# A change to a kernel

A Trainium2 kernel in raw Bass for eight cores. Each change is traced through the code before it is run; then its result is given, and at the end why.

## The inputs

From the reference program:

~~~python
D_MODEL = 2048
BATCH = 8
SEQ = 2048
DEPTH = 1
MEM_LEN = 256
CONV_WIDTH = D_MODEL // 4
CONV_GROUPS = 8
CONV_K = 3
DIFF_WIDTH = D_MODEL // 2
DIFF_VDIM = 128
DIFF_HALF = 64
DIFF_HEADS = DIFF_WIDTH // DIFF_VDIM
MEM_WIDTH = D_MODEL // 4
MEM_HEADS = 4
MEM_HEAD_DIM = MEM_WIDTH // MEM_HEADS
MIX_WIDTH = CONV_WIDTH + DIFF_WIDTH + MEM_WIDTH
IN_SPLITS = [CONV_WIDTH, CONV_WIDTH, CONV_WIDTH,
             DIFF_WIDTH, DIFF_WIDTH, DIFF_WIDTH, MEM_WIDTH]
IN_WIDTH = sum(IN_SPLITS)
ROT_DIM = DIFF_HALF // 4
ROPE_THETA = 500000.0
FFN_HIDDEN = -(-(8 * D_MODEL) // (3 * 256)) * 256
Q_BLOCK = 128
EPS = 1e-6
kernel_name = "hybrid_conv_diffattn_memxattn_layer"
def setup_inputs(seed: int = 0) -> dict:
    key = jax.random.key(seed)
    ks = jax.random.split(key, 26)
    f32 = jnp.float32
    L, D = DEPTH, D_MODEL
    def nrm(k, shape, scale):
        return jax.random.normal(k, shape, f32) * scale
    def gain(k, shape):
        return 1.0 + 0.05 * jax.random.normal(k, shape, f32)
    x = jax.random.normal(ks[0], (BATCH, SEQ, D), f32)
    mem = jax.random.normal(ks[1], (BATCH, MEM_LEN, D), f32)
    offsets = jax.random.randint(ks[2], (BATCH, 1), 0, 4096, dtype=jnp.int32)
    positions = offsets + jnp.arange(SEQ, dtype=jnp.int32)[None, :]
    return {
        "x": x,
        "mem": mem,
        "positions": positions,
        "g_mix": gain(ks[3], (L, D)),
        "g_mem": gain(ks[4], (L, D)),
        "w_in": nrm(ks[5], (L, D, IN_WIDTH), D ** -0.5),
        "conv_w": nrm(ks[6], (L, CONV_K, CONV_WIDTH), CONV_K ** -0.5),
        "g_conv_out": gain(ks[7], (L, CONV_WIDTH)),
        "g_dq": gain(ks[8], (L, DIFF_HALF)),
        "g_dk": gain(ks[9], (L, DIFF_HALF)),
        "lam_q1": nrm(ks[10], (L, DIFF_HALF), 0.1),
        "lam_k1": nrm(ks[11], (L, DIFF_HALF), 0.1),
        "lam_q2": nrm(ks[12], (L, DIFF_HALF), 0.1),
        "lam_k2": nrm(ks[13], (L, DIFF_HALF), 0.1),
        "g_sub": gain(ks[14], (L, DIFF_VDIM)),
        "w_mem_kv": nrm(ks[15], (L, D, 2 * MEM_WIDTH), D ** -0.5),
        "g_mq": gain(ks[16], (L, MEM_HEAD_DIM)),
        "g_mk": gain(ks[17], (L, MEM_HEAD_DIM)),
        "g_mem_out": gain(ks[18], (L, MEM_WIDTH)),
        "w_o": nrm(ks[19], (L, MIX_WIDTH, D), MIX_WIDTH ** -0.5),
        "g_ffn": gain(ks[20], (L, D)),
        "w_gate": nrm(ks[21], (L, D, FFN_HIDDEN), D ** -0.5),
        "w_up": nrm(ks[22], (L, D, FFN_HIDDEN), D ** -0.5),
        "w_down": nrm(ks[23], (L, FFN_HIDDEN, D), FFN_HIDDEN ** -0.5),
    }
~~~

## The kernel

This version passes the check below. Parts that the changes do not touch are left out, as marked.

~~~python
import contextlib
import itertools
import numpy as np
import concourse.bass as bass
import concourse.mybir as mybir
from concourse.bass_utils import run_bass_kernel_spmd
F32 = mybir.dt.float32
BF16 = mybir.dt.bfloat16
I32 = mybir.dt.int32
AF = mybir.ActivationFunctionType
ALU = mybir.AluOpType
AX = mybir.AxisListType
ENGS = ("pe", "act", "dve", "pool", "sp")
S = 2048
D = 2048
NT = 16
KC = 16
HID = 5632
NHC = 44
NU = 4
UC = 11
# ... lines 22 to 28 stand in the diff
    def __init__(self, name, alone=False):
        self.name = name
        self.w = None
        self.r = {}
        self.alone = alone
class Op:
    __slots__ = ("eng", "fn", "waits", "signal", "tick", "dma", "pos")
    def __init__(self, eng, fn):
        self.eng = eng
        self.fn = fn
        self.waits = []
        self.signal = False
        self.tick = None
        self.dma = None
        self.pos = None
class Prog:
    def __init__(self, nc):
        self.nc = nc
        self.streams = {e: [] for e in ENGS}
        self.waited = {e: {} for e in ENGS}
        self.dma_count = {}
        self.final_tokens = []
    def _add_wait(self, o, eng, t):
        wd = self.waited[eng]
        if t[0] == "c":
            if t[1] == eng and eng == "pe":
                return
            if wd.get(t[1], -1) >= t[2]:
                return
            wd[t[1]] = t[2]
            self.streams[t[1]][t[2]].signal = True
            o.waits.append(t)
        else:
            if wd.get(("d", t[1]), -1) >= t[2]:
# ... lines 63 to 100 left out
    def settle(self, eng, bufs):
        o = Op(eng, None)
        o.pos = len(self.streams[eng])
        for b in bufs:
            if b.w is not None:
                self._add_wait(o, eng, b.w)
            for t in b.r.values():
                self._add_wait(o, eng, t)
        self.streams[eng].append(o)
    def emit(self):
        nc = self.nc
        fin_waits = list(self.final_tokens)
# ... lines 113 to 121 left out
        with contextlib.ExitStack() as es:
# ... lines 123 to 126 left out
            def run(ename, eng):
# ... lines 128 to 140 left out
                if ename == "sp":
# ... lines 142 to 159 left out
            def _(eng):
                run("sp", eng)
# ... lines 162 to 165 left out
        mult = 2 if dtype in (F32, I32) else 1
# ... lines 167 to 172 left out
class SlotPool:
    def __init__(self, P, name, slots, loads):
        self.P = P
        self.name = name
        self.slots = slots
        self.bufs = [Buf("%s%d" % (name, i)) for i in range(len(slots))]
        self.loads = loads
        self.next = 0
        self.free = list(range(len(slots)))
        self.where = {}
        self.pump()
    def pump(self):
        while self.free and self.next < len(self.loads):
            si = self.free.pop(0)
            key, fn = self.loads[self.next]
            self.next += 1
            o_ap, i_ap = fn(self.slots[si])
            self.P.op("pool", lambda e, o_ap=o_ap, i_ap=i_ap: e.dma_start(out=o_ap, in_=i_ap),
                      writes=[self.bufs[si]], dma_key="%s%d" % (self.name, si))
            self.where[key] = si
    def get(self, key):
        si = self.where[key]
        return self.slots[si], self.bufs[si]
    def release(self, key):
        si = self.where.pop(key)
        self.free.append(si)
        self.pump()
GAP = -1.0
# ... lines 201 to 203 left out
def build():
# ... lines 205 to 217 left out
    with contextlib.ExitStack() as es:
        NAR = 106416
        arena_t = es.enter_context(nc.sbuf_tensor("arena", [128, NAR], BF16))
        ps = es.enter_context(nc.psum_tensor("ps", [128, 4096], F32))
        AR = Arena(arena_t[:, :], NAR)
        P = Prog(nc)
# ... lines 224 to 240 left out
        def run_due(force=False):
            i = 0
            while i < len(soon):
                if force or soon[i][0] <= tickno[0]:
                    soon.pop(i)[1]()
                    i = 0
                else:
                    i += 1
        def tick():
            tickno[0] += 1
            run_due()
        fbanks = [list(range(8))]
        def take():
            while not fbanks[0]:
                assert soon
                tick()
            return fbanks[0].pop(0)
        def give(b):
            fbanks[0].append(b)
# ... lines 260 to 293 left out
        bhT = [Buf("hT%d" % t) for t in range(NT)]
        NV = NT * 2 * 129
        QKTs, Vxs, setbase = [None, None], [None, None], [None, None]
        for s_ in (1, 0):
# ... lines 298 to 300 left out
            Vxs[s_] = AR.alloc(NV)[:, 0:NV].rearrange("p (t h d) -> p t h d", t=NT, h=2)
        bQs = [[Buf("Q%d_%d" % (s_, t)) for t in range(NT)] for s_ in range(2)]
        bVs = [[Buf("V%d_%d" % (s_, t)) for t in range(NT)] for s_ in range(2)]
# ... lines 304 to 309 left out
        bPT = [Buf("PT0"), Buf("PT1")]
# ... lines 311 to 320 left out
        brs = Buf("rs")
# ... lines 322 to 327 left out
        btts = [Buf("tt0")]
        bavss = [[Buf("av%d" % i) for i in range(4)] for _ in range(2)]
        bysb = [Buf("y0"), Buf("y1")]
        bmst = [Buf("mst0"), Buf("mst1")]
# ... lines 332 to 361 left out
        def xload(t):
            s_ = t % 3
            src = x_d[t * 128:(t + 1) * 128, :] if t < NT else mem_d[(t - NT) * 128:(t - NT + 1) * 128, :]
            P.op("sp", lambda e: e.dma_start(out=xs[s_], in_=src), writes=[bxs[s_]], dma_key="xs%d" % s_)
        def wl(blk, ui, k=16):
            n = 4096 // k
            P.op("pool", lambda e: e.dma_start(out=U[ui].rearrange("p (k n) -> p k n", k=k), in_=wmix_d[blk].rearrange("p (k n) -> p k n", k=k)),
                 writes=[bU[ui]], dma_key="w%d" % ui)
        xload(0)
        P.op("sp", lambda e: e.dma_start(out=posi, in_=pos_d), writes=[brope], dma_key="pos")
        P.op("sp", lambda e: e.dma_start(out=tmpc, in_=cst_d[:, NPC:NPC + 640]), writes=[btmpc], dma_key="cst1")
        P.op("sp", lambda e: e.dma_start(out=cst, in_=cst_d[:, 0:NPC]), writes=[bcst], dma_key="cst")
        xload(1)
        xload(2)
        for blk, ui in ((6, 0), (7, 1), (8, 2)):
            wl(blk, ui)
# ... lines 378 to 386 left out
        dve(lambda e: e.memset(Vxs[0][:, :, :, 128:129], 1.0), [], bVs[0])
# ... lines 388 to 419 left out
        def rsqrt_act(dst, src, n, reads, writes):
            act(lambda e: e.activation(out=dst, in_=src, func=AF.Ln, scale=1.0 / n, bias=epsb), list(reads) + [beps], writes)
# ... lines 422 to 426 left out
        def trans_rows(xb_, bxb_, g_fm, dstT, dcols, bdst):
            for g in range(2):
# ... lines 429 to 441 left out
                yield 8 * T128
# ... lines 443 to 446 left out
        def mm_group(out, lhs, rhs, nk, reads, bk, cost, step):
            for k0 in range(0, nk, step):
# ... lines 449 to 455 left out
                yield cost * (min(nk, k0 + step) - k0)
# ... lines 457 to 467 left out
        def head_norm(bk, si, gain, ng, nd, rope_t):
# ... lines 469 to 475 left out
            def h2():
                rsqrt_act(st8[:, 8:8 + ng], st8[:, 0:ng], float(nd), [bst8[si]], [bst8[si]])
                if rope_t is not None:
# ... lines 479 to 485 left out
                    pool(lambda e: e.tensor_tensor(out=a3.rearrange("p g (s f) -> p g s f", s=2), in0=t3[:, :, 0:16].rearrange("p g (s f) -> p g s f", s=2), in1=cb, op=ALU.mult), [btmp[si], brope, brs], [ba, brs])
                    pool(lambda e: e.tensor_tensor(out=b3[:, :, 0:8], in0=t3[:, :, 8:16], in1=sn, op=ALU.mult), [btmp[si], brope], [bb1])
                    pool(lambda e: e.tensor_tensor(out=b3[:, :, 8:16], in0=t3[:, :, 0:8], in1=sp_, op=ALU.mult), [btmp[si], brope], [bb2])
                    pool(lambda e: e.tensor_tensor(out=t3[:, :, 0:16], in0=a3, in1=b3, op=ALU.add), [ba, bb1, bb2], [btmp[si], brs])
# ... lines 490 to 492 left out
                                              in1=st8[:, 8:8 + ng].unsqueeze(2).to_broadcast([128, ng, nd]), op=ALU.mult), [btmp[si], bst8[si]], [bqb[si]])
                done.append(1)
            done = []
            after(1, h1)
            return done
        def mid_tr(keep=1):
            if len(pend_tr) > keep:
                f, rd = pend_tr.pop(0)
                while not rd:
                    tick()
                bk = take()
                f(bk, 0)
                give(bk)
                yield 4 * T128
        def proj_tile(hp, t, uqk, uv):
            s_ = hp % 2
            QKT, Vx = QKTs[s_], Vxs[s_]
            tsl = slice(t * 128, (t + 1) * 128)
            si = tcnt[0] % 2
            tcnt[0] += 1
            wq, wv = wpair(uqk), w16(uv)
            bk = take()
            mg = mm_group(bank(bk), lambda kc: hT[:, kc, tsl], lambda kc: wq[:, :, kc, :], 16, [bU[uqk], bU[uqk + 1], bhT[t]], bk, T512, 4)
            for _ in range(3):
                yield next(mg)
            yield from mid_tr()
            yield from mg
            rd = head_norm(bk, si, c_gqk, 8, 64, t)
            pend_tr.append((lambda b_, off: qk_tail(QKT[:, :, tsl], bQs[s_][t], si, b_, off), rd))
            bk = take()
            yield from mm_group(bank(bk, 256), lambda kc: hT[:, kc, tsl], lambda kc: wv[:, kc, :], 16, [bU[uv], bhT[t]], bk, T256, 8)
            act(lambda e: e.activation(out=Vx[:, t, :, 0:128], in_=bank(bk, 256).rearrange("p (h d) -> p h d", h=2), func=AF.Copy), [PB[bk]], [bVs[s_][t]])
            give(bk)
        def flush_tr():
            while pend_tr:
# ... lines 528 to 537 stand in the diff
        bcstg = [Buf("cstg0"), Buf("cstg1")]
        bssq = [Buf("ssq%d" % g) for g in range(4)]
        braw = [[Buf("raw%d_%d" % (j, g)) for g in range(4)] for j in range(4)]
        bmixd = [[Buf("mixd%d_%d" % (c, g)) for g in range(4)] for c in range(12)] + [[[Buf("mixd%d_%d" % (c, g)) for g in range(8)] for c in range(12, 13)][0]]
        mixT = hT
        bMT = [[Buf("mixT%d_%d" % (g, c)) for c in range(4)] for g in range(4)]
        pend_sq = [None]
        def mix_load(tg):
            P.settle("sp", bhT[4 * tg:4 * tg + 4])
            tsl = slice(tg * 512, (tg + 1) * 512)
            P.op("sp", lambda e: e.dma_start(out=mixT[:, 0:3, tsl], in_=raw_d[0:3, :, tsl].rearrange("c p t -> p c t")),
                 reads=[braw[k][tg] for k in range(3)], writes=[bMT[tg][0]], dma_key="mx0_%d" % tg)
            P.op("sp", lambda e: e.dma_start(out=mixT[:, 4:10, tsl], in_=mix_d[4:10, :, tsl].rearrange("c p t -> p c t")),
                 reads=[bmixd[k][tg] for k in range(4, 10)], writes=[bMT[tg][2]], dma_key="mx1_%d" % tg)
            P.op("sp", lambda e: e.dma_start(out=mixT[:, 12:16, tsl], in_=mix_d[12:16, :, tsl].rearrange("c p t -> p c t")),
                 reads=bmixd[12][2 * tg:2 * tg + 2], writes=[bMT[tg][3]], dma_key="mx2_%d" % tg)
        def conv_scale(tg):
            tsl = slice(tg * 512, (tg + 1) * 512)
            for j in range(4):
                b = bMT[tg][j // 3]
                dve(lambda e, j=j: e.scalar_tensor_tensor(out=mixT[:, j, tsl], in0=mixT[:, j, tsl], scalar=c_gconv[:, j:j + 1], in1=ssq[:, tg, :], op0=ALU.mult, op1=ALU.mult),
                    [b, bcst, bssq[tg]], [b])
        def conv_sq():
            if pend_sq[0] is not None:
                j, tg, i = pend_sq[0]
                pend_sq[0] = None
                bk = take()
                pe(lambda e: e.matmul(bank(bk), lhsT=onesb, rhs=sqc[i], start=True, stop=True), [bsqc[i], bones], [PB[bk]])
                if j == 0:
                    dve(lambda e: e.tensor_copy(ssq[:, tg, :], bank(bk)), [PB[bk]], [bssq[tg]])
                else:
                    dve(lambda e: e.tensor_tensor(out=ssq[:, tg, :], in0=bank(bk), in1=ssq[:, tg, :], op=ALU.add), [PB[bk], bssq[tg]], [bssq[tg]])
                give(bk)
                yield T512
# ... lines 572 to 575 left out
        def conv(j, ua, ub):
            wA, wB = w16(ua), w16(ub)
            for tg in range(4):
                tsl = slice(tg * 512, (tg + 1) * 512)
                rt = bhT[4 * tg:4 * tg + 4]
                i = tg % 2
                z = z2[i]
                zc = z[:, 16:528]
                c0 = 128 * (j % 2)
                bk = take()
                yield from mm_group(bank(bk), lambda kc: wA[:, kc, 0:128], lambda kc: hT[:, kc, tsl], 16, [bU[ua]] + rt, bk, T512, 4)
                act(lambda e, bk=bk: e.activation(out=uS, in_=bank(bk), func=AF.Copy), [PB[bk]], [buS])
                give(bk)
                bk = take()
                mg = mm_group(bank(bk), lambda kc: wA[:, kc, 128:256], lambda kc: hT[:, kc, tsl], 16, [bU[ua]] + rt, bk, T512, 4)
                yield next(mg)
                yield next(mg)
                yield from conv_sq()
                yield from mg
                if tg == 0:
                    pool(lambda e, z=z: e.memset(z[:, 0:16], 0.0), [], [bz2[i]])
                else:
                    dve(lambda e, z=z, zp=z2[1 - i]: e.tensor_copy(z[:, 14:16], zp[:, 526:528]), [bz2[1 - i]], [bz2[i]])
                dve(lambda e, bk=bk, zc=zc: e.tensor_tensor(out=zc, in0=bank(bk), in1=uS, op=ALU.mult), [PB[bk], buS], [bz2[i]])
                give(bk)
                dve(lambda e, zc=zc: e.tensor_scalar(out=y1, in0=zc, scalar1=c_convw[:, j, 2:3], scalar2=None, op0=ALU.mult), [bz2[i], bcst], [by1])
                dve(lambda e, z=z: e.scalar_tensor_tensor(out=y1, in0=z[:, 15:527], scalar=c_convw[:, j, 1:2], in1=y1, op0=ALU.mult, op1=ALU.add), [bz2[i], bcst, by1], [by1])
                dve(lambda e, z=z: e.scalar_tensor_tensor(out=y1, in0=z[:, 14:526], scalar=c_convw[:, j, 0:1], in1=y1, op0=ALU.mult, op1=ALU.add), [bz2[i], bcst, by1], [by1])
                bk = take()
                yield from mm_group(bank(bk), lambda kc: wB[:, kc, c0:c0 + 128], lambda kc: hT[:, kc, tsl], 16, [bU[ub]] + rt, bk, T512, 4)
                dve(lambda e, bk=bk: e.tensor_tensor(out=y1, in0=bank(bk), in1=y1, op=ALU.mult), [PB[bk], by1], [by1])
                give(bk)
                def c1(i=i, tsl=tsl, tg=tg):
                    act(lambda e: e.activation(out=sqc[i], in_=y1, func=AF.Square), [by1], [bsqc[i]])
                    if j < 3:
                        pool(lambda e: e.tensor_copy(cstg[i], y1), [by1], [bcstg[i]])
                        P.op("sp", lambda e: e.dma_start(out=raw_d[j][:, tsl], in_=cstg[i]), reads=[bcstg[i]], writes=[braw[j][tg]], dma_key="raw%d" % i)
                    else:
                        P.settle("pool", bhT[4 * tg:4 * tg + 4])
                        pool(lambda e: e.tensor_copy(mixT[:, 3, tsl], y1), [by1], [bMT[tg][1]])
                        mix_load(tg)
                    pend_sq[0] = (j, tg, i)
                after(2, c1)
        def conv_flush():
            for _ in range(4):
                yield GAP
            yield from conv_sq()
        conv_bufs = bz2 + [buS, by1] + bsqc + bcstg + bssq
# ... lines 624 to 626 left out
        def attn(hp, mem=None):
            s_ = hp % 2
            QKT, Vx = QKTs[s_], Vxs[s_]
            steps = [(hh, g, s) for hh in range(2) for g in range(8) for s in range(g + 1)]
            def qk(i, hh, g, s):
# ... lines 632 to 641 left out
                pe(f, [bQs[s_][2 * g], bQs[s_][2 * g + 1], bQs[s_][2 * s], bQs[s_][2 * s + 1]], [PB[sp_], PB[sp_ + 1]])
            def pv(i, hh, g, s):
# ... lines 644 to 657 left out
                pe(f, [bPT[i % 2], bVs[s_][2 * s], bVs[s_][2 * s + 1]], [PB[4], PB[5]])
            def finish(h, gp, par):
                if not fbanks[0]:
# ... lines 661 to 670 left out
                pe(tr, [bysb[par], bsm], [PB[bk]])
# ... lines 672 to 674 left out
                else:
                    dve(lambda e: e.tensor_copy(out=mst[par], in_=pvb[:, 0:512]), [PB[bk]], [bmst[par]])
                    P.op("sp", lambda e: e.dma_start(out=mix_d[mo][:, tsl], in_=mst[par]), reads=[bmst[par]], writes=[bmixd[mo][gp]], dma_key="mst%d" % par)
                give(bk)
            def epilogue(hh, g):
                h = 2 * hp + hh
# ... lines 681 to 683 left out
                av, bavs = avs[par], bavss[par]
# ... lines 685 to 691 left out
                dve(lambda e: e.tensor_tensor(out=t4, in0=o4, in1=r4, op=ALU.mult), ab + [bs], [btts[0]])
                dve(lambda e: e.scalar_tensor_tensor(out=av[:, 256 * od:256 * od + 256].rearrange("p (q d) -> p q d", q=2), in0=t4[:, :, 1, :], scalar=neglam, in1=t4[:, :, 0, :], op0=ALU.mult, op1=ALU.add),
                    [btts[0], blam], bavs[2 * od:2 * od + 2])
                for qt in range(2):
                    n = 2 * od + qt
                    dve(lambda e, n=n: e.scalar_tensor_tensor(out=junk, in0=av[:, n * 128:(n + 1) * 128], scalar=1.0, in1=av[:, n * 128:(n + 1) * 128], op0=ALU.mult, op1=ALU.mult, accum_out=st[:, 4 + n:5 + n]),
                        [bavs[n]], [btts[0], bs])
                if od:
# ... lines 700 to 702 left out
                    after(5, lambda: pool(lambda e: e.tensor_tensor(out=ysb[par].rearrange("p (n c) -> p n c", n=4), in0=av.rearrange("p (n c) -> p n c", n=4),
                                                                    in1=c_gsub.unsqueeze(1).to_broadcast([128, 4, 128]), op=ALU.mult), bavs + [bcst], [bysb[par]]))
                    after(9, lambda: finish(h, gp, par))
            rest = list(range(len(steps)))
# ... lines 707 to 717 left out
            while cur is not None:
# ... lines 719 to 722 left out
                act(lambda e, src=src, dst=dst, scale=scale: e.activation(out=dst, in_=src, func=AF.Exp, scale=scale), [PB[sp_], PB[sp_ + 1]], [bPT[i % 2]])
                if diag:
                    dm = PT[i % 2].rearrange("p (b c) -> p b c", b=4)[:, :, 0:128]
                    dve(lambda e, dm=dm: e.tensor_tensor(out=dm, in0=dm, in1=masknb.unsqueeze(1).to_broadcast([128, 4, 128]), op=ALU.min), [bPT[i % 2], bsm], [bPT[i % 2]])
                cur = nxt(i + 1)
                yield wt
# ... lines 729 to 731 left out
                while cur is None and mem is not None and mem.left():
                    yield 1.0
                    cur = nxt(i + 1)
                i += 1
        def phase(att, fill, rate):
            credit = 0.0
            done = False
            used = left = 0.0
            for w in att:
                tick()
                credit = min(credit + w * rate, 3 * rate)
                while credit > 0 and not done:
                    c = next(fill, None)
                    if c is None:
                        done = True
                    elif c < 0:
                        break
                    else:
                        tick()
                        credit -= c
                        used += c
            for c in fill:
                tick()
                left += max(c, 0)
            LOG.append((rate, used, left, credit))
        def chain_(*gs):
            for g in gs:
                if callable(g):
                    g()
                else:
                    yield from g
# ... lines 763 to 770 left out
        for t in range(NT):
            drain(trans_rows(xb[t % 2], bxb[t % 2], c_gmix, hT, slice(t * 128, (t + 1) * 128), bhT[t]))
            if t + 2 < NT + 2:
                norm_rows(xs[(t + 2) % 3], bxs[(t + 2) % 3], xb[t % 2], bxb[t % 2], stx[t % 2], bstx[t % 2])
                if t + 5 < NT + 2:
# ... lines 776 to 780 left out
            if t == 8:
                wl(20, 3)
            if t == 10:
                wl(21, 4)
            if t > 0:
                drain(proj_tile(0, t - 1, 0, 2))
        drain(trans_rows(xb[0], bxb[0], c_gmem, memT, slice(0, 128), bmemT))
        drain(proj_tile(0, NT - 1, 0, 2))
        drain(trans_rows(xb[1], bxb[1], c_gmem, memT, slice(128, 256), bmemT))
        for i in range(3):
            wl(9 + i, i)
        drain(flush_tr())
        run_due(True)
        P.settle("dve", bxs + [btmpc, blam, brope] + bxb)
        dve(lambda e: e.memset(Vxs[1][:, :, :, 128:129], 1.0), [], bVs[1] + bQs[1] + conv_bufs[:-4] + btts + bavss[0] + bavss[1] + bysb + bmst)
        fbanks[0] = [6, 7]
        sqmK = sqc[0][:, 0:256]
        rimK = uS[:, 0:256]
        def mem_k():
            for hm in range(4):
                ui = 3 + hm // 2
                w = w16(ui)
                c0 = 128 * (hm % 2)
                bk = take()
                yield from mm_group(bank(bk, 256), lambda kc: w[:, kc, c0:c0 + 128], lambda kc: memT[:, kc, :], 16, [bU[ui], bmemT], bk, T256, 8)
                act(lambda e, bk=bk: e.activation(out=sqmK, in_=bank(bk, 256), func=AF.Square), [PB[bk]], [bsqc[0]])
                yield GAP
                pe(lambda e, bk=bk: e.matmul(bank(bk, 256, 256), lhsT=onesb, rhs=sqmK, start=True, stop=True), [bsqc[0], bones], [PB[bk]])
                rsqrt_act(rimK, bank(bk, 256, 256), 128.0, [PB[bk]], [buS])
                dve(lambda e, bk=bk, hm=hm: e.scalar_tensor_tensor(out=KmT[:, hm * 256:(hm + 1) * 256], in0=bank(bk, 256), scalar=c_gmk, in1=rimK, op0=ALU.mult, op1=ALU.mult),
                    [PB[bk], buS, bcst], [bKmT])
                give(bk)
        def mem_v():
            for mt in range(2):
                for half in range(2):
                    w = w16(3 + half)
                    bk = take()
# ... lines 818 to 825 stand in the diff
        ybm = [AR.alloc(2 * 512) for _ in range(2)]
        c_gmq = AR.alloc(512, F32)
        c_gmo = AR.alloc(512, F32)
        st5 = [AR.alloc(16, F32) for _ in range(2)]
        assert AR.off <= conv_end
        mem_bufs = [bmemT] + conv_bufs[:-4]
        bgm = Buf("gm")
        bQmT = [[Buf("QmT%d_%d" % (a, b)) for b in range(2)] for a in range(2)]
        bym = [Buf("ym0"), Buf("ym1")]
        bybm = [Buf("ybm0"), Buf("ybm1")]
        bst5 = [Buf("st50"), Buf("st51")]
        SCM = float(128.0 ** -0.5)
        def qm_tile(t):
            si = tcnt[0] % 2
            tcnt[0] += 1
            tsl = slice(t * 128, (t + 1) * 128)
            wq = wpair(3)
            bk = take()
            mg = mm_group(bank(bk), lambda kc: hT[:, kc, tsl], lambda kc: wq[:, :, kc, :], 16, [bU[3], bU[4], bhT[t]], bk, T512, 4)
            for _ in range(3):
                yield next(mg)
            yield from mid_tr()
            yield from mg
            rd = head_norm(bk, si, c_gmq, 4, 128, None)
            g, n = t // 2, t % 2
            def f(b_, off):
                qk_tail(QmT[g % 2][:, :, n * 128:(n + 1) * 128], bQmT[g % 2][n], si, b_, off)
                MA.got.append(t)
            pend_tr.append((f, rd))
        class MemAtt:
            def __init__(self):
                self.got = []
                self.d2 = []
                self.d3 = []
# ... lines 860 to 865 left out
            def step(self, i):
# ... lines 867 to 887 left out
                return (512, SCM, False, lambda: pe(pv, [bPT[i % 2], bVm], [PB[4], PB[5]]), lambda: self.end(g, p), 1.0)
            def end(self, g, p):
# ... lines 890 to 893 left out
                dve(lambda e: e.reciprocal(st[:, 0:4].rearrange("p (q m) -> p q m", q=2), acc[:, :, :, 128]), ab, [bs])
                dve(lambda e: e.tensor_tensor(out=y.rearrange("p (q h d) -> p q h d", q=2, h=4)[:, :, 2 * p:2 * p + 2, :], in0=acc[:, :, :, 0:128],
                                              in1=st[:, 0:4].rearrange("p (q m) -> p q m", q=2).unsqueeze(3).to_broadcast([128, 2, 2, 128]), op=ALU.mult), ab + [bs], [by])
                if p == 0:
                    return
                def m1():
                    if g >= 2 and g - 2 not in self.d3:
                        after(1, m1)
                        return
                    after(3, m2)
                    for n in range(2):
                        act(lambda e, n=n: e.activation(out=yb[:, n * 512:(n + 1) * 512], in_=y[:, n * 512:(n + 1) * 512], func=AF.Square, accum_out=st[:, 4 + n:5 + n]), [by], [byb, bs])
                    rsqrt_act(st[:, 8:10], st[:, 4:6], 512.0, [bs], [bs])
                def m2():
                    self.d2.append(g)
                    after(4, m3)
                    for n in range(2):
                        dve(lambda e, n=n: e.scalar_tensor_tensor(out=yb[:, n * 512:(n + 1) * 512], in0=y[:, n * 512:(n + 1) * 512], scalar=st[:, 8 + n:9 + n], in1=c_gmo, op0=ALU.mult, op1=ALU.mult), [by, bs, bgm], [byb])
                def m3():
                    if not fbanks[0]:
                        after(1, m3)
                        return
                    bk = take()
                    pvb = bankb(bk)
                    def tr(e):
                        ins = None
                        for hm in range(4):
                            for n in range(2):
                                ins = e.transpose(pvb[:, (2 * hm + n) * 128:(2 * hm + n + 1) * 128], yb[:, n * 512 + hm * 128:n * 512 + (hm + 1) * 128], identb)
                        return ins
                    pe(tr, [byb, bsm], [PB[bk]])
                    dve(lambda e: e.tensor_copy(yb, pvb), [PB[bk]], [byb])
                    give(bk)
                    P.op("sp", lambda e: e.dma_start(out=mix_d[12:16, :, g * 256:(g + 1) * 256].rearrange("h p t -> p h t"), in_=yb.rearrange("p (h t) -> p h t", h=4)), reads=[byb], writes=[bmixd[12][g]], dma_key="mm%d" % k)
# ... lines 928 to 947 stand in the diff
        NSET0 = setbase[0]
        wo_w = {}
        s0u = [arena_t[:, NSET0 + 4096 * i:NSET0 + 4096 * (i + 1)] for i in range(3)]
        bs0u = [Buf("s0u%d" % i) for i in range(3)]
        def wlo(blk, ap, buf, key):
            P.op("pool", lambda e: e.dma_start(out=ap.rearrange("p (k n) -> p k n", k=8), in_=wmix_d[blk].rearrange("p (k n) -> p k n", k=8)), writes=[buf], dma_key=key)
        def to_conv():
            for e_ in ("act", "dve", "pool", "sp"):
                P.settle(e_, [bgm, bmemT] + bym + bybm + bst5 + bQmT[0] + bQmT[1])
        def wo_early():
            P.settle("dve", bsq + btmp + bqb)
# ... lines 959 to 971 stand in the diff
        rows = [arena_t[:, o:o + 4096].bitcast(F32) for o in (conv_end - 2 * 4096, conv_end - 3 * 4096, conv_end - 4096)]
        xb2 = [arena_t[:, scr_base:scr_base + 2048], arena_t[:, att_base - 512:att_base + 1536]]
        assert conv_end - 3 * 4096 >= att_base + 1536
# ... lines 975 to 987 stand in the diff
            return (idx, fn)
        def dl(idx):
            def fn(slot):
                return (slot.rearrange("p (k n) -> p k n", k=UC), wd_d[idx].rearrange("p (k n) -> p k n", k=UC))
# ... lines 992 to 1001 stand in the diff
            tg = t // 4
            row, br = rows[t % 3], brow[t % 3]
            def lhs(c):
                if c in (10, 11):
                    return mix3[:, c - 10, tsl]
                return mixT[:, c, tsl]
            bk = take()
            (wa, ba), (wb, bb) = WO[24 + cg], WO[28 + cg]
            drain(mm_group(bank(bk), lhs, lambda c: (wa if c < 8 else wb)[:, c % 8, :], 16, [ba, bb] + bMT[tg] + [bmix3[0][tg], bmix3[1][tg]], bk, T512, 16))
            dve(lambda e: e.tensor_tensor(out=row[:, cg * 512:(cg + 1) * 512], in0=bank(bk), in1=row[:, cg * 512:(cg + 1) * 512], op=ALU.add), [PB[bk], br], [br])
            give(bk)
        def wo_end(t):
            tsl = slice(t * 128, (t + 1) * 128)
            row, br = rows[t % 3], brow[t % 3]
            if t + 2 < NT:
                if t == 0:
                    conv_scale(3)
                    P.settle("sp", bssq)
                rload(t + 2)
            P.op("sp", lambda e: e.dma_start(out=run_d[tsl, :], in_=row), reads=[br], writes=brun[t], dma_key="rst%d" % (t % 3))
            norm_rows(row, br, xb2[t % 2], bxb2[t % 2], stx[t % 2], bstx[t % 2])
# ... lines 1023 to 1031 stand in the diff
        for t in range(2, NT):
            for cg in range(4):
                wo_mm(t, cg)
                if cg == 1:
                    if t == 2:
                        wo_tr(0)
                    wo_tr(t - 1)
            wo_end(t)
        AR.off = setbase[0]
        actT = AR.alloc(UC * S).rearrange("p (c t) -> p c t", c=UC)
        dslots = [AR.alloc(UC * 512) for _ in range(2)]
        sg = [AR.alloc(1024) for _ in range(2)]
        NSTG = 16
        assert conv_end - 16 * 1024 >= AR.off
        AR.off = conv_end - 16 * 1024
        rtf_ = [AR.alloc(512, F32) for _ in range(NSTG)]
        bactT = [Buf("actT0"), Buf("actT1")]
# ... lines 1049 to 1055 stand in the diff
        P.settle("act", brow)
        DP = SlotPool(P, "dn", dslots, [dl(i) for i in range(16)])
        dcnt = [0]
        for u in range(NU):
            for ci in range(UC):
                hc = u * UC + ci
                sgw, bg = GP.get(2 * hc)
                suw, bu = GP.get(2 * hc + 1)
                wg, wu = sgw.rearrange("p (k n) -> p k n", k=16), suw.rearrange("p (k n) -> p k n", k=16)
                for tb in range(2):
                    set_ = (ci * 2 + tb) % 2
                    b0 = 4 * set_
                    def mm(e, wg=wg, wu=wu, tb=tb, b0=b0):
                        ins = None
                        for (w, bo_) in ((wg, b0), (wu, b0 + 2)):
                            for kc in range(KC):
                                for hf in range(2):
                                    tsl = slice(tb * 1024 + hf * 512, tb * 1024 + (hf + 1) * 512)
                                    ins = e.matmul(bank(bo_ + hf), lhsT=w[:, kc, :], rhs=hT[:, kc, tsl], start=(kc == 0), stop=(kc == KC - 1))
# ... lines 1075 to 1080 stand in the diff
                GP.release(2 * hc)
                GP.release(2 * hc + 1)
            dst_d = out_d if u == NU - 1 else run_d
            steps = [(cg, t) for cg in range(4) for t in range(NT)]
            PF = 11
            def load(i):
                cg_, t_ = steps[i]
                s_ = (dcnt[0] + i) % NSTG
                rows_ = slice(t_ * 128, (t_ + 1) * 128)
                P.op("act", lambda e, s_=s_, rows_=rows_, cg_=cg_: e.dma_start(out=rtf_[s_], in_=run_d[rows_, cg_ * 512:(cg_ + 1) * 512]), reads=[brun[t_][cg_]], writes=[brtf[s_]], dma_key="rf%d" % s_)
            for i in range(PF):
                load(i)
            for i, (cg, t) in enumerate(steps):
                if t == 0:
                    sdw, bdw = DP.get(u * 4 + cg)
                    wdv = sdw.rearrange("p (k n) -> p k n", k=UC)
                rsl = slice(t * 128, (t + 1) * 128)
                s = (dcnt[0] + i) % NSTG
                bk = (dcnt[0] + i) % 8
                if i + PF < len(steps):
                    load(i + PF)
                def mm(e, bk=bk, wdv=wdv, rsl=rsl):
                    ins = None
                    for ci in range(UC):
                        ins = e.matmul(bank(bk), lhsT=actT[:, ci, rsl], rhs=wdv[:, ci, :], start=(ci == 0), stop=(ci == UC - 1))
                    return ins
                pe(mm, [bdw, bactT[t // 8]], [PB[bk]])
                dve(lambda e, bk=bk, s=s: e.tensor_tensor(out=rtf_[s], in0=bank(bk), in1=rtf_[s], op=ALU.add), [PB[bk], brtf[s]], [brtf[s]])
                P.op("sp", lambda e, s=s, rsl=rsl, cg=cg, dst_d=dst_d: e.dma_start(out=dst_d[rsl, cg * 512:(cg + 1) * 512], in_=rtf_[s]), reads=[brtf[s]], writes=[brun[t][cg]],
                     dma_key="ow%d" % s, final=(u == NU - 1))
                if t == NT - 1:
                    DP.release(u * 4 + cg)
            dcnt[0] += len(steps)
        P.emit()
# ... lines 1115 to 1119 left out
def _prep_weights(w_in, w_mem_kv, w_o, w_gate, w_up, w_down):
# ... lines 1121 to 1126 left out
    for hp in range(4):
        for base in (1536, 2560, 3584):
            blocks.append(_blkA(w_in, base + r(hp * 256, (hp + 1) * 256)))
# ... lines 1130 to 1133 left out
    for half in range(2):
        for cg in range(4):
            sub = w_o[half * 1024:(half + 1) * 1024, cg * 512:(cg + 1) * 512]
# ... lines 1137 to 1140 left out
    for hc in range(NHC):
        wgu[2 * hc] = _blkA(w_gate, r(hc * 128, (hc + 1) * 128))
        wgu[2 * hc + 1] = _blkA(w_up, r(hc * 128, (hc + 1) * 128))
    wd = np.empty((16, 128, UC * 512), np.float32)
    for u in range(NU):
        for cg in range(4):
            sub = w_down[u * UC * 128:(u + 1) * UC * 128, cg * 512:(cg + 1) * 512]
            wd[u * 4 + cg] = sub.reshape(UC, 128, 512).transpose(1, 0, 2).reshape(128, UC * 512)
# ... lines 1149 to 1168 left out
def kernel(x, mem, positions, g_mix, g_mem, w_in, conv_w, g_conv_out, g_dq, g_dk,
# ... lines 1170 to 1189 left out
    res = run_bass_kernel_spmd(nc, in_maps, core_ids=list(range(8)))
    return np.stack([r["out"] for r in res.results], 0).astype(np.float32)
~~~

## The check

Each version is built for the chip and then run in the instruction-level simulator with its race detector on. The run must end, and the outputs must be finite and agree with the reference within bounds. A version can fail by a data race, a semaphore race, a deadlock, NaN or inf, wrong values, a read of memory that it has not written, or a refusal by the build. The simulator fills memory that was never written with NaN and refuses most reads of bytes that still belong to an earlier tile.

## Change 1, to the kernel above

~~~diff
--- before.py
+++ after.py
@@ -22,7 +22,7 @@
 EPS = 1e-6
 LAM_INIT = 0.2
 NCST = 2372
-RATE = (1.42, 1.75, 1.82, 1.73)
+RATE = (1.62, 1.6, 1.82, 1.73)
 LOG = []
 class Buf:
     __slots__ = ("name", "w", "r", "alone")
@@ -528,10 +528,11 @@
                 for _ in range(5 if len(pend_tr) == 1 else 1):
                     yield GAP
                 yield from mid_tr(0)
-        def proj(hp, uqk, uv):
-            for t in range(NT):
+        def proj(hp, uqk, uv, t0=0, t1=NT):
+            for t in range(t0, t1):
                 yield from proj_tile(hp, t, uqk, uv)
-            yield from flush_tr()
+            if t1 == NT:
+                yield from flush_tr()
         bz2 = [Buf("z0"), Buf("z1")]
         buS, by1 = Buf("uS"), Buf("y1")
         bsqc = [Buf("sqc0"), Buf("sqc1")]
@@ -818,8 +819,6 @@
                     yield from mm_group(bank(bk, 256), lambda kc: memT[:, kc, mt * 128:(mt + 1) * 128], lambda kc: w[:, kc, :], 16, [bU[3 + half], bmemT], bk, T256, 8)
                     act(lambda e, bk=bk, mt=mt, half=half: e.activation(out=Vm4[:, mt, 2 * half:2 * half + 2, 0:128], in_=bank(bk, 256).rearrange("p (h d) -> p h d", h=2), func=AF.Copy), [PB[bk]], [bVm])
                     give(bk)
-        phase(attn(0), chain_(mem_k(), lambda: (wl(22, 3), wl(23, 4)), proj(1, 0, 2), lambda: [wl(12 + i, i) for i in range(3)],
-                              mem_v(), lambda: (wl(18, 3), wl(19, 4))), RATE[0])
         AR.off = cb_
         QmT = [AR.alloc(4 * 256).rearrange("p (h t) -> p h t", h=4) for _ in range(2)]
         ym = [AR.alloc(2 * 512, F32) for _ in range(2)]
@@ -928,20 +927,27 @@
                     self.d3.append(g)
                 after(2, m1)
         MA = MemAtt()
-        def qm_all():
+        def qm_init():
             for e_ in ("act", "dve", "sp"):
                 P.settle(e_, mem_bufs)
             P.op("sp", lambda e: e.dma_start(out=c_gmq, in_=cst_d[:, 1348:1860]), writes=[bgm], dma_key="gmq")
             P.op("sp", lambda e: e.dma_start(out=c_gmo, in_=cst_d[:, 1860:2372]), writes=[bgm], dma_key="gmo")
+        def qm_first():
+            for t in range(4):
+                yield from qm_tile(t)
+            yield from flush_tr()
+        def qm_rest():
             for t in range(NT):
-                while MA.n < 2 * (t // 2) - 2:
-                    yield GAP
-                yield from qm_tile(t)
-                if t < NT - 1:
-                    yield from proj_tile(2, t, 0, 2)
-            wl(0, 3)
-            wl(4, 4)
-            yield from proj_tile(2, NT - 1, 0, 2)
+                yield from proj_tile(2, t, 0, 2)
+                if t + 4 < NT:
+                    while MA.n < 2 * ((t + 4) // 2) - 2:
+                        yield GAP
+                    yield from qm_tile(t + 4)
+                if t + 4 == NT - 1:
+                    wl(0, 3)
+                    wl(4, 4)
+            for i in range(3):
+                wl(15 + i, i)
             yield from flush_tr()
             while MA.n < 16:
                 yield GAP
@@ -959,13 +965,15 @@
             P.settle("pool", bQs[0] + bVs[0])
             for i, blk in enumerate((24, 28, 25)):
                 wlo(blk, s0u[i], bs0u[i], "s0u%d" % i)
-        phase(attn(1, MA), chain_(qm_all(), lambda: [wl(15 + i, i) for i in range(3)]), RATE[1])
+        phase(attn(0), chain_(mem_k(), lambda: (wl(22, 3), wl(23, 4)), proj(1, 0, 2, 0, 6), mem_v(), lambda: (wl(18, 3), wl(19, 4)), proj(1, 0, 2, 6),
+                              lambda: [wl(12 + i, i) for i in range(3)], qm_init, qm_first()), RATE[0])
+        phase(attn(1, MA), qm_rest(), RATE[1])
         run_due(True)
-        phase(attn(2), chain_(proj(3, 0, 2), lambda: (to_conv(), wl(2, 0), wl(5, 1), wl(3, 2)), conv(0, 3, 4), lambda: wl(1, 3)), RATE[2])
+        to_conv()
+        phase(attn(2), chain_(conv(0, 3, 4), lambda: wl(1, 3), proj(3, 0, 2), lambda: (wl(2, 0), wl(5, 1), wl(3, 2))), RATE[2])
         wo_early()
         phase(attn(3), chain_(conv(1, 3, 4), lambda: (wl(29, 3, 8), wl(26, 4, 8)), conv(2, 0, 1), lambda: wl(30, 0, 8),
                               conv(3, 2, 1), lambda: (wl(27, 1, 8), wl(31, 2, 8)), conv_flush()), RATE[3])
-        run_due(True)
         v8 = lambda a: a.rearrange("p (k n) -> p k n", k=8)
         WO = {24: (v8(s0u[0]), bs0u[0]), 28: (v8(s0u[1]), bs0u[1]), 25: (v8(s0u[2]), bs0u[2]), 29: (v8(U[3]), bU[3]), 26: (v8(U[4]), bU[4]),
               30: (v8(U[0]), bU[0]), 27: (v8(U[1]), bU[1]), 31: (v8(U[2]), bU[2])}
@@ -975,13 +983,12 @@
         brow = [Buf("row%d" % i) for i in range(3)]
         bxb2 = [Buf("xb2%d" % i) for i in range(2)]
         brun = [[Buf("run%d_%d" % (t, c)) for c in range(4)] for t in range(NT)]
-        tail_bufs = [brs] + conv_bufs[:-4] + btts + bavss[0] + bavss[1] + bysb + bmst + bPT
+        tail_bufs = [brs] + btts + bavss[0] + bavss[1] + bysb + bmst + bPT
         for e_ in ("sp", "act", "pool", "dve"):
-            P.settle(e_, tail_bufs)
+            P.settle(e_, conv_bufs[:-4])
         AR.off = setbase[1]
         gslots = [AR.alloc(2048) for _ in range(6)]
         assert AR.off <= setbase[0]
-        P.settle("pool", bQs[1] + bVs[1])
         def gl(idx):
             def fn(slot):
                 return (slot.rearrange("p (k n) -> p k n", k=16), wgu_d[idx].rearrange("p (k n) -> p k n", k=16))
@@ -992,10 +999,8 @@
             return (idx, fn)
         def rload(t):
             P.op("sp", lambda e: e.dma_start(out=rows[t % 3], in_=x_d[t * 128:(t + 1) * 128, :]), writes=[brow[t % 3]], dma_key="row%d" % (t % 3))
-        fbanks[0] = list(range(8))
         rload(0)
         rload(1)
-        GP = SlotPool(P, "g", gslots, [gl(i) for i in range(88)])
         bhf = bhT
         def wo_mm(t, cg):
             tsl = slice(t * 128, (t + 1) * 128)
@@ -1023,9 +1028,16 @@
         def wo_tr(t):
             P.settle("dve", bMT[t // 4])
             drain(trans_rows(xb2[t % 2], bxb2[t % 2], c_gffn, hT, slice(t * 128, (t + 1) * 128), bhf[t]))
-        for t in range(2):
-            for cg in range(3):
-                wo_mm(t, cg)
+        for cg in range(3):
+            wo_mm(0, cg)
+        run_due(True)
+        fbanks[0] += list(range(6))
+        for e_ in ("sp", "act", "pool", "dve"):
+            P.settle(e_, tail_bufs)
+        P.settle("pool", bQs[1] + bVs[1] + brow[:2])
+        GP = SlotPool(P, "g", gslots, [gl(i) for i in range(88)])
+        for cg in range(3):
+            wo_mm(1, cg)
         for t in range(2):
             wo_mm(t, 3)
             wo_end(t)
@@ -1049,7 +1061,7 @@
         bsg = [Buf("sg0"), Buf("sg1")]
         brtf = [Buf("rf%d" % i) for i in range(NSTG)]
         wo_bufs = bs0u + bU
-        wo_tr(NT - 1)
+        fbanks[0] = [4, 5]
         for e_ in ("act", "dve", "pool"):
             P.settle(e_, wo_bufs + bmix3[0] + bmix3[1] + bxb2)
         P.settle("sp", brow)
@@ -1075,6 +1087,9 @@
                         return ins
                     pe(mm, [bg, bu] + bhf[8 * tb:8 * tb + 8], [PB[b0], PB[b0 + 1], PB[b0 + 2], PB[b0 + 3]])
                     s = set_
+                    if hc == 0 and tb == 0:
+                        wo_tr(NT - 1)
+                        P.settle("act", bxb2)
                     act(lambda e, b0=b0, s=s: e.activation(out=sg[s], in_=ps[:, 512 * b0:512 * b0 + 1024], func=AF.Silu), [PB[b0], PB[b0 + 1]], [bsg[s]])
                     dve(lambda e, b0=b0, s=s, ci=ci, tb=tb: e.tensor_tensor(out=actT[:, ci, tb * 1024:(tb + 1) * 1024], in0=ps[:, 512 * (b0 + 2):512 * (b0 + 2) + 1024], in1=sg[s], op=ALU.mult),
                         [PB[b0 + 2], PB[b0 + 3], bsg[s]], [bactT[tb]])
~~~

### Trace

1. The hunks in order.
 - `RATE`: pacing only.
 - `proj`: gains `t0, t1`; it flushes `pend_tr` only at `t1 == NT`.
 - The `phase(attn(0), ...)` call moves below the mem definitions.
 - `qm_all` splits into `qm_init`, `qm_first` and `qm_rest` (`QmT`, `bgm`, U[3], U[4]).
 - Phase 0 places `mem_v` between two parts of `proj(1)`; `qm_init` and `qm_first` follow.
 - Phase 2: `to_conv()` comes first, then `conv(0)`, then `proj(3)`.
 - `run_due(True)` after phase 3 goes.
 - `tail_bufs` loses the conv buffers; only `conv_bufs[:-4]` is settled before the row loads.
 - The settle of `bQs[1] + bVs[1]`, the eight-bank list and `GP` move after the first loads.
 - `wo_mm(0, 0..2)` runs on banks 6 and 7, then `run_due(True)`, the settle of `tail_bufs`, `GP` and `wo_mm(1, ...)`.
 - `wo_tr(15)` moves into the first FFN unit, on banks 4 and 5.

2. Split `proj`. Tiles 0 to 5 leave one entry in `pend_tr`. `mem_v` does not touch it. Tile 6 pushes another only after its own `mid_tr`, and tile 7 pops the older one. `tcnt` keeps alternating, so `si` does not collide. U[3] and U[4] go 20/21, then 22/23 after `mem_k`, then 18/19 after `mem_v`. Each `wl` writes `bU` after the emitted readers. This closes.

3. Is the mem overlay written over `memT` or the `mem_k` scratch too early? `qm_init` settles `mem_bufs = [bmemT] + conv_bufs[:-4]` on act, dve and sp. In the new chain it comes after `mem_k` and `mem_v`, so all their readers are emitted. `qm_first` fills `QmT[0]` and `QmT[1]` (tiles 0 to 3) and its flush appends them to `MA.got`. Closed by the chain order.

4. Does `qm_rest` stall? At t=0, tile 4 needs `MA.n >= 2`; at t=2, tile 6 needs 4. Groups 0 and 1 are ready, giving 4 steps. At t=4, tile 8 needs 6, so group 2 (tiles 4, 5) must be popped. The queue runs proj0, qm4, proj1, qm5, proj2, qm6, and qm5 is popped inside qm6. At t=11 tile 15 is issued, then `wl(0,3)` and `wl(4,4)` replace blocks whose readers are emitted. At the end `wl(15+i, i)` follows proj tile 15. No cycle.

5. Phase 2. After phase 1 and `run_due(True)`, `to_conv()` settles the mem buffers on act, dve, pool and sp. `conv(0)` reads U[3] and U[4], loaded with blocks 0 and 4. `wl(1,3)` follows it. `proj(3)` uses blocks 15 to 17, then 2, 5 and 3 are loaded. `pend_sq` of `conv(0)` waits until `conv(1)`; its `sqc[1]` has its own Buf and is not reused before `conv(1)`. Closed.

6. Late `wo_tr(15)`. The first FFN matmul holds banks 0 to 3; the transposes take 4 and 5, and the next set waits through `PB`. Tile 0 to 7 reads need no tile 15; the second unit reads `bhf[8:16]`. Does anything overwrite `xb2[1]` before PE reads it? Act settles `bxb2` before the first `sg` write, so its later `rtf_` loads are ordered. The first `actT` write on dve waits for `bsg`, hence for that settle. `dslots`, loaded by pool earlier, end below `conv_end - 16*1024` by the assert on `AR.off`, while `xb2[1]` starts at `att_base - 512`; step 7 places that above. Closed.

7. The row loads. `rload` declares only `writes=[brow[t % 3]]`; anything aliasing must be settled on sp beforehand, or ordered before the load in some other way. The base code settled all of `tail_bufs`, including `bavss`, `bysb`, `bmst`, after `run_due(True)`. The new code settles only `conv_bufs[:-4]`. Do the rows lie wholly in conv space? `rows[0]` is conv_end-8192 to -4096; `rows[1]` is conv_end-12288 to -8192. The allocation lines are left out, so size it from use. The mem overlay from `cb_` is 2048 + 4096 + 2048 + 2048 + 64 = 10304 elements, and `AR.off <= conv_end` holds. Conv in natural types is z 2112, uS 1024, y1 1024, sqc 1024, cstg 1024, ssq 4096 = 10304 as well. So conv_end is most likely `cb_ + 10304`, and `rows[1]` starts at `cb_ - 1984`, inside the attention scratch. That agrees with the assert `conv_end - 3*4096 >= att_base + 1536`, stated against `att_base` and not `cb_`, and with `xb2[1]` being pushed to `att_base - 512`. It puts conv_end-16384 near `att_base`-2560 at the lowest, which fits step 6.

8. What lies in those 1984 elements? The Buf order is tt, av, ysb, mst. If allocation follows it, mst takes 1024 and ysb the next 1024, so `rows[1]` covers mst, all of `ysb[1]` and 448 elements of `ysb[0]`. These allocation lines are not printed, so this is inference.

9. Is that scratch still live? The last epilogue (hp 3, hh 1, g 7) queues `after(5, ...)` for the pool write of `ysb[par]` and `after(9, ...)` for `finish`, whose PE transposes read `ysb`. The old `run_due(True)` emitted them before the settle. Now `rload(1)` is emitted first and `run_due(True)` comes after `wo_mm(0, ...)`; ticks from leftover fill might emit some earlier, but sp still gets no wait on `bysb` or `bavss`. A pending pool write carries `bysb[par]` only, so it has no wait on `brow[1]`. The two writes have no ordering in either direction. The later settle of `tail_bufs` on sp comes after the load was issued, and the Trainium skill's DMA page says ordering a dependent transfer needs a completion wait.

10. Other moves there. `wo_mm(0, ...)` needs only group 0 of `bMT` and `bmix3`, finished earlier. `fbanks[0] += range(6)` gives no duplicate. `GP` waits for `bQs[1] + bVs[1]` after `finish`. These close.

11. Forecast. The riskiest new access is the DMA into `rows[1]`, freed of its waits on the attention scratch while the last head's `ysb` write and transposes are pending. If the inferred layout holds, a race between pool or PE and that DMA is met first; a corrupted row would follow. If the unseen layout puts the rows above the live scratch, nothing else found would fail.

Verdict before the run: it fails with a data race (chance of passing: 40 in 100).

### Result

The version failed with a data race.

~~~text
RaceCondition: Single-core race (core 0)
WRITE(arena) without proper synchronization with prior op WRITE(arena) that updates d_row1 to 16, but this WRITE only waited on d_row1 >= 0. The prior op is SDMA packets on HWDGE queue of SP (qSPDynamicHW) engines 0,1,2,3,4,5,6,7,8,9,10,11,12,13,14,15 (#80 on engine 0).
Prior Instruction I-26781 :  SP DMACopy out=[dt.float32@arena_set+46256:[[53208, 128], [1, 2048]]] in=[dt.float32@x_set+262144:[[2048, 128], [1, 2048]]] queue=qSPDynamicHW mode=Copy oob_is_err=True cce_op=AluOpType.bypass single_packet=False ant_dge_precooked=True  update:S[d_row1]+=16
Current Instruction I-26240 :  PL TensorTensor out=[dt.bfloat16@arena_set+92960:[[106416, 128], [1, 512]]] in=[dt.float32@arena_set+45712:[[53208, 128], [1, 512]], dt.float32@arena_set+580:[[53208, 128], [0, 4], [1, 128]]] op=AluOpType.mult  update:S[s_pool]++1
~~~

## Trying a fix

Step 9: `d_row1` is `rload(1)`. In bf16 elements the row starts at 2 × 46256 = 92512 and ends at 96608; the Pool product at 92960 to 93472 is the late `ysb[par]` write inside it. The load must follow `run_due(True)` and sp's `tail_bufs` settle; `rows[0]` can stay early.

~~~diff
--- before.py
+++ after.py
@@ -1001,5 +1001,4 @@
             P.op("sp", lambda e: e.dma_start(out=rows[t % 3], in_=x_d[t * 128:(t + 1) * 128, :]), writes=[brow[t % 3]], dma_key="row%d" % (t % 3))
         rload(0)
-        rload(1)
         bhf = bhT
         def wo_mm(t, cg):
@@ -1035,4 +1034,5 @@
         for e_ in ("sp", "act", "pool", "dve"):
             P.settle(e_, tail_bufs)
+        rload(1)
         P.settle("pool", bQs[1] + bVs[1] + brow[:2])
         GP = SlotPool(P, "g", gslots, [gl(i) for i in range(88)])
~~~

The deferred `ysb` write and its transposes are then emitted before sp settles their buffers, so `rload(1)` waits for both. `wo_mm(0, ...)` uses only `rows[0]`, and `brow[1]` gets its load before the Pool settle and `wo_mm(1, ...)`. No space or count changes. The remaining risk is a fault hidden behind this one, chiefly in the late `wo_tr(15)` beside the FFN buffers, whose allocation is partly unseen. That risk looks moderate. Chance of passing: 85 in 100.

The patched version passed the check.

The pass confirms that row 1's early load was the fault and that `rload(0)` may stay early; the patched version was not run on a chip. The patch cures it, giving up the overlap of that one load with `wo_mm(0, ...)`. The code shows another place: `run_due(True)` and an SP settle of `bavss`, `bysb` and `bmst` ahead of the early loads, at the cost of more of the new overlap. That placement was not run.

## Why change 1 failed

The rule comes from `Prog`: an engine waits only on the Bufs that an op declares or settles. Before the change, `run_due(True)` and then SP's settle of `tail_bufs`, which holds `bavss`, `bysb` and `bmst`, stood ahead of both row loads.

A chip could be harmed: a load that lands before the multiply has part of its row overwritten, and one that lands between the multiply and the transposes overwrites `ysb`.

The trace in hindsight. The forecast was right. Step 9 decided it, on the overlap from steps 7 and 8. Those rested on left-out allocation lines, and the message bears out the part that matters: the reported write starts 448 elements into the row, the predicted split of `ysb[0]` and `ysb[1]`.

Step 6 is false at "step 7 places that above": the assert gives only `att_base` <= 92512 - 1536 = 90976, an upper bound, so `att_base - 512` is not shown to lie above 104800 - 16384 = 88416. The patched version keeps that code, so its pass settles the doubt for the simulator only. Step 7's "which fits step 6" has the same gap: its figure is a lower bound on conv_end-16384, and step 6 needs an upper one.

Step 9 is false at "carries `bysb[par]` only": the op also reads `bavss` and `bcst`; `brow[1]` is still absent, so the conclusion stands.

Step 2 is false at "leave one entry": `mid_tr` pops only when `len(pend_tr) > 1` and runs before the push, so tiles 0 to 5 leave two entries, those of tiles 4 and 5. Tile 6, not tile 7, pops the older one, before its own `head_norm` reuses that `si`, so that step's conclusion stands too.

Step 3 is inexact at "its flush appends them": `mid_tr` inside `qm_tile(2)` and `qm_tile(3)` already appends tiles 0 and 1, and the flush appends only tiles 2 and 3. All four are in `MA.got` when `qm_first` ends, so its conclusion stands.

To carry over. When a change moves a load into reused memory ahead of a settle or of `run_due(True)`, compute the destination's range and check that every Buf overlapping it, with deferred writers and readers already emitted, is settled on the loading engine first, declared by the load itself, or ordered before the load in some other way.
